# First hidden block of each MLP: second staging buffer, split turn and low-part steps, reordered norm and weight-split work at the layer boundary

A Trainium2 kernel in raw Bass, reviewed for correctness before it was run.

## The reference

~~~python
import math
import jax, jax.numpy as jnp
from jax import lax
import numpy as np
D_MODEL = 2048
BATCH = 1
SEQ = 256
DEPTH = 2
CHUNK = 64
N_MIXERS = 2
N_ATTN_LAYERS = (DEPTH + 1) // 2
N_SGU_LAYERS = DEPTH // 2
HEAD_DIM = 64
N_HEADS = D_MODEL // HEAD_DIM
N_KV_HEADS = 4
GROUP = N_HEADS // N_KV_HEADS
Q_WIDTH = N_HEADS * HEAD_DIM
KV_WIDTH = N_KV_HEADS * HEAD_DIM
QKV_WIDTH = Q_WIDTH + 2 * KV_WIDTH
WINDOW = 128
WINDOW_CHUNKS = WINDOW // CHUNK
BAND = WINDOW_CHUNKS * CHUNK
ROT_DIM = HEAD_DIM // 4
ROPE_THETA = 500000.0
NEG_INF = -1e30
SGU_BLOCK = 128
SGU_WIDTH = D_MODEL
SGU_GROUPS = 8
SGU_GROUP_DIM = SGU_WIDTH // SGU_GROUPS
D_FF = 4 * D_MODEL
NORM_EPS = 1e-6
POS_OFFSET_MAX = 65536
kernel_name = "hybrid_swa_sink_gmlp_trunk"
def rms_norm(x, g):
    xf = x.astype(jnp.float32)
    y = xf * lax.rsqrt(jnp.mean(xf * xf, axis=-1, keepdims=True) + NORM_EPS)
    return (y * g.astype(jnp.float32)).astype(x.dtype)
def partial_rotary(t, cos, sin):
    half = ROT_DIM // 2
    tr = t[..., :ROT_DIM].astype(jnp.float32)
    t1, t2 = tr[..., :half], tr[..., half:]
    rot = jnp.concatenate([t1 * cos - t2 * sin, t2 * cos + t1 * sin], axis=-1)
    return jnp.concatenate([rot.astype(t.dtype), t[..., ROT_DIM:]], axis=-1)
def chunk_band(t):
    parts = []
    for s in range(WINDOW_CHUNKS - 1, -1, -1):
        if s == 0:
            parts.append(t)
        else:
            pad = [(0, 0), (s, 0)] + [(0, 0)] * (t.ndim - 2)
            parts.append(jnp.pad(t[:, :-s], pad))
    return jnp.concatenate(parts, axis=2)
def sliding_window_sink_attention(h, positions, w_qkv, w_o, sinks):
    B, S, _ = h.shape
    n_chunks = S // CHUNK
    qkv = h @ w_qkv
    q = qkv[..., :Q_WIDTH].reshape(B, S, N_HEADS, HEAD_DIM)
    k = qkv[..., Q_WIDTH:Q_WIDTH + KV_WIDTH].reshape(B, S, N_KV_HEADS, HEAD_DIM)
    v = qkv[..., Q_WIDTH + KV_WIDTH:].reshape(B, S, N_KV_HEADS, HEAD_DIM)
    inv_freq = ROPE_THETA ** (-jnp.arange(0, ROT_DIM, 2, dtype=jnp.float32) / ROT_DIM)
    ang = positions.astype(jnp.float32)[..., None] * inv_freq
    cos = jnp.cos(ang)[:, :, None, :]
    sin = jnp.sin(ang)[:, :, None, :]
    q = partial_rotary(q, cos, sin)
    k = partial_rotary(k, cos, sin)
    q = q.reshape(B, n_chunks, CHUNK, N_KV_HEADS, GROUP, HEAD_DIM).astype(jnp.float32)
    kb = chunk_band(k.reshape(B, n_chunks, CHUNK, N_KV_HEADS, HEAD_DIM)).astype(jnp.float32)
    vb = chunk_band(v.reshape(B, n_chunks, CHUNK, N_KV_HEADS, HEAD_DIM)).astype(jnp.float32)
    shift_j = (WINDOW_CHUNKS - 1) - jnp.arange(BAND) // CHUNK
    valid = jnp.arange(n_chunks)[:, None] >= shift_j[None, :]
    scale = 1.0 / math.sqrt(HEAD_DIM)
    scores = jnp.einsum('bcqkgd,bcjkd->bckgqj', q, kb) * scale
    scores = jnp.where(valid[None, :, None, None, None, :], scores, NEG_INF)
    sink = sinks.astype(jnp.float32).reshape(1, 1, N_KV_HEADS, GROUP, 1, 1)
    m = jnp.maximum(jnp.max(scores, axis=-1, keepdims=True), sink)
    p = jnp.exp(scores - m)
    probs = p / (jnp.sum(p, axis=-1, keepdims=True) + jnp.exp(sink - m))
    o = jnp.einsum('bckgqj,bcjkd->bcqkgd', probs, vb)
    o = o.reshape(B, S, Q_WIDTH).astype(h.dtype)
    return o @ w_o
def chunked_spatial_gating(h, w_in, ln_g, ln_b, w_s, b_s):
    B, S, _ = h.shape
    z = jax.nn.gelu(h @ w_in)
    u, v = z[..., :SGU_WIDTH], z[..., SGU_WIDTH:]
    vf = v.astype(jnp.float32)
    mu = jnp.mean(vf, axis=-1, keepdims=True)
    var = jnp.mean(jnp.square(vf - mu), axis=-1, keepdims=True)
    vn = (vf - mu) * lax.rsqrt(var + NORM_EPS) * ln_g.astype(jnp.float32) + ln_b.astype(jnp.float32)
    vn = vn.reshape(B, S // SGU_BLOCK, SGU_BLOCK, SGU_GROUPS, SGU_GROUP_DIM)
    cidx = jnp.arange(SGU_BLOCK) // CHUNK
    mask = cidx[None, :] <= cidx[:, None]
    ws = jnp.where(mask[None], w_s.astype(jnp.float32), 0.0)
    sv = jnp.einsum('gij,bnjgc->bnigc', ws, vn) + b_s.astype(jnp.float32).T[:, :, None]
    gated = u.astype(jnp.float32) * sv.reshape(B, S, SGU_WIDTH)
    return gated.astype(h.dtype) @ w_out_placeholder_guard(w_s, gated) if False else None
def w_out_placeholder_guard(a, b):
    return a
def sgu_mixer(h, w_in, ln_g, ln_b, w_s, b_s, w_out):
    B, S, _ = h.shape
    z = jax.nn.gelu(h @ w_in)
    u, v = z[..., :SGU_WIDTH], z[..., SGU_WIDTH:]
    vf = v.astype(jnp.float32)
    mu = jnp.mean(vf, axis=-1, keepdims=True)
    var = jnp.mean(jnp.square(vf - mu), axis=-1, keepdims=True)
    vn = (vf - mu) * lax.rsqrt(var + NORM_EPS) * ln_g.astype(jnp.float32) + ln_b.astype(jnp.float32)
    vn = vn.reshape(B, S // SGU_BLOCK, SGU_BLOCK, SGU_GROUPS, SGU_GROUP_DIM)
    cidx = jnp.arange(SGU_BLOCK) // CHUNK
    mask = cidx[None, :] <= cidx[:, None]
    ws = jnp.where(mask[None], w_s.astype(jnp.float32), 0.0)
    sv = jnp.einsum('gij,bnjgc->bnigc', ws, vn) + b_s.astype(jnp.float32).T[:, :, None]
    gated = u.astype(jnp.float32) * sv.reshape(B, S, SGU_WIDTH)
    return gated.astype(h.dtype) @ w_out
def squared_relu_mlp(h, w_up, w_down):
    return jnp.square(jax.nn.relu(h @ w_up)) @ w_down
def setup_inputs(seed: int = 0) -> dict:
    key = jax.random.key(seed)
    ks = jax.random.split(key, 16)
    f32 = jnp.float32
    x = jax.random.normal(ks[0], (BATCH, SEQ, D_MODEL), f32)
    offsets = jax.random.randint(ks[1], (BATCH, 1), 0, POS_OFFSET_MAX, dtype=jnp.int32)
    positions = offsets + jnp.arange(SEQ, dtype=jnp.int32)[None, :]
    norm_gains = 1.0 + 0.05 * jax.random.normal(ks[2], (DEPTH, 4, D_MODEL), f32)
    attn_w_qkv = jax.random.normal(ks[3], (N_ATTN_LAYERS, D_MODEL, QKV_WIDTH), f32) * D_MODEL ** -0.5
    attn_w_o = jax.random.normal(ks[4], (N_ATTN_LAYERS, Q_WIDTH, D_MODEL), f32) * Q_WIDTH ** -0.5
    attn_sinks = jax.random.normal(ks[5], (N_ATTN_LAYERS, N_HEADS), f32)
    sgu_w_in = jax.random.normal(ks[6], (N_SGU_LAYERS, D_MODEL, 2 * SGU_WIDTH), f32) * D_MODEL ** -0.5
    sgu_ln_g = 1.0 + 0.05 * jax.random.normal(ks[7], (N_SGU_LAYERS, SGU_WIDTH), f32)
    sgu_ln_b = 0.02 * jax.random.normal(ks[8], (N_SGU_LAYERS, SGU_WIDTH), f32)
    sgu_w_s = jax.random.normal(ks[9], (N_SGU_LAYERS, SGU_GROUPS, SGU_BLOCK, SGU_BLOCK), f32) * SGU_BLOCK ** -0.5
    sgu_b_s = 0.1 * jax.random.normal(ks[10], (N_SGU_LAYERS, SGU_GROUPS, SGU_BLOCK), f32)
    sgu_w_out = jax.random.normal(ks[11], (N_SGU_LAYERS, SGU_WIDTH, D_MODEL), f32) * SGU_WIDTH ** -0.5
    mlp_w_up = jax.random.normal(ks[12], (DEPTH, D_MODEL, D_FF), f32) * D_MODEL ** -0.5
    mlp_w_down = jax.random.normal(ks[13], (DEPTH, D_FF, D_MODEL), f32) * D_FF ** -0.5
    return {"x": x, "positions": positions, "norm_gains": norm_gains,
            "attn_w_qkv": attn_w_qkv, "attn_w_o": attn_w_o, "attn_sinks": attn_sinks,
            "sgu_w_in": sgu_w_in, "sgu_ln_g": sgu_ln_g, "sgu_ln_b": sgu_ln_b,
            "sgu_w_s": sgu_w_s, "sgu_b_s": sgu_b_s, "sgu_w_out": sgu_w_out,
            "mlp_w_up": mlp_w_up, "mlp_w_down": mlp_w_down}
def reference(x, positions, norm_gains, attn_w_qkv, attn_w_o, attn_sinks,
              sgu_w_in, sgu_ln_g, sgu_ln_b, sgu_w_s, sgu_b_s, sgu_w_out,
              mlp_w_up, mlp_w_down):
    h = x
    for i in range(DEPTH):
        g = norm_gains[i]
        j = i // N_MIXERS
        a = rms_norm(h, g[0])
        if i % N_MIXERS == 0:
            a = sliding_window_sink_attention(a, positions, attn_w_qkv[j], attn_w_o[j], attn_sinks[j])
        else:
            a = sgu_mixer(a, sgu_w_in[j], sgu_ln_g[j], sgu_ln_b[j], sgu_w_s[j], sgu_b_s[j], sgu_w_out[j])
        h = h + rms_norm(a, g[1])
        c = squared_relu_mlp(rms_norm(h, g[2]), mlp_w_up[i], mlp_w_down[i])
        h = h + rms_norm(c, g[3])
    return h
_drawn_inputs = setup_inputs
def setup_inputs(seed=0):
    import zlib
    import numpy as np
    out = dict(_drawn_inputs(seed))
    spreads = {}
    factors = {'attn_sinks': 6.809, 'sgu_ln_b': 5.769}
    for name, (base, spread) in spreads.items():
        noise = np.random.default_rng([zlib.crc32(name.encode()), seed]).standard_normal(out[name].shape)
        drawn = base * np.exp(spread * noise) if base else spread * noise
        out[name] = __import__('jax').numpy.asarray(drawn.astype(out[name].dtype))
    for name, factor in factors.items():
        out[name] = (out[name] * factor).astype(out[name].dtype)
    return out
~~~

## The kernel before

This version passed the check below.

Parts that the change does not touch are left out, as marked.

~~~python
import math
from contextlib import ExitStack, contextmanager
import numpy as np
import concourse.bass as bass
from concourse import mybir
F32 = mybir.dt.float32
F32R = mybir.dt.float32r
I32 = mybir.dt.int32
ALU = mybir.AluOpType
ACT = mybir.ActivationFunctionType
AX_X = mybir.AxisListType.X
P = 128
SEQ = 256
TOK = SEQ // P
D = 2048
KB = D // P
COL = 512
NB = D // COL
SLAB_KB = 2
SLAB = SLAB_KB * COL
RAW_SLOTS = 4
SLOTS = 8
LEAD = 3
PAIRS = KB // SLAB_KB // 2
QUARTERS = 4
HEADS, HD, KVH = 32, 64, 4
GROUP = HEADS // KVH
PAIRED = GROUP // 2
CHUNK = 64
ROT = HD // 4
HALF = ROT // 2
THETA = 500000.0
SG = 8
SGD = D // SG
EPS = 1e-6
SCALE = 1.0 / math.sqrt(HD)
UNIT = [(0, 0), (1, 0), (2, 0), (0, 1), (1, 1), (2, 1), (3, 0), (3, 1)]
UNITS = len(UNIT)
B_KV, B_Q, B_WO = 0, 1, 5
B_MLP0 = B_WO + NB
B_V = B_MLP0 + 2 * NB * QUARTERS
B_U, B_OUT = B_V + NB, B_V + 2 * NB
B_MLP1 = B_V + 3 * NB
BLOCKS = B_MLP1 + 2 * NB * QUARTERS
T_MLP0 = 2 * UNITS
T_V = T_MLP0
T_U = T_V + UNITS
T_MLP1 = T_U + UNITS
TWO_PI = 2 * math.pi
# ... lines 50 to 52 left out
ROUNDER = 1.5 * 2.0 ** 23
PI_MAX = float(np.nextafter(np.float32(math.pi), np.float32(0)))
# ... lines 55 to 68 left out
def trunk(nc, x, positions, gains, w_qkv, w_o, sinks, w_in, ln_g, ln_b, w_s, b_s, w_out, w_up, w_down, out):
    ctx = ExitStack()
    with ctx:
        def sb(name, shape, dt=F32):
            return ctx.enter_context(nc.sbuf_tensor(name, shape, dt))
        def bank(name):
            return ctx.enter_context(nc.psum_tensor(name, [P, COL], F32))
        def sem(name):
            return ctx.enter_context(nc.semaphore(name))
# ... lines 78 to 86 left out
        gain = sb("gain", [P, D])
        s = sb("s", [P, TOK, COL])
        work = sb("work", [P, 3072])
        ident = sb("ident", [P, P])
# ... lines 91 to 111 left out
        sink_rows = sb("sink_rows", [P, HEADS])
        neg_sink = sb("neg_sink", [P, KVH, 2, 2])
        mx = sb("mx", [P, 2, PAIRED])
        neg_max = sb("neg_max", [P, 2, PAIRED])
        sink_arg = sb("sink_arg", [P, 2, PAIRED])
        sink_exp = sb("sink_exp", [P, 2, PAIRED])
        p_sum = sb("p_sum", [P, 2, PAIRED])
        den = sb("den", [P, 2, PAIRED])
        r_den = sb("r_den", [P, 2, PAIRED])
        stats = sb("stats", [P, TOK, NB, 6])
        moments = sb("moments", [P, TOK, 2])
        yf = y[:, :, :].rearrange("p t n -> p (t n)")
        k_sb = yf[:, 0:1024].rearrange("p (t n) -> p t n", t=TOK)
        kT = yf[:, 1024:2048].rearrange("p (g n) -> p g n", g=KVH)
        qT = yf[:, 2048:3072].rearrange("p (c h n) -> p c h n", c=4, h=PAIRED)
        k_cur = yf[:, 3072:3072 + SEQ]
        probs = [buf[:, 0:1024].rearrange("p (b n) -> p b n", b=2) for buf in (work, gain)]
        pT = work[:, 1024:2048].rearrange("p (b n) -> p b n", b=2)
        v_band = work[:, 2048:2816].rearrange("p (v n) -> p v n", v=3)
        v_cur = work[:, 2816:3008].rearrange("p (v n) -> p v n", v=3)
        ws_raw = s[:, :, :].rearrange("p t (g n) -> p (t g) n", n=P)
        sT = work[:, 0:4 * SEQ].rearrange("p (k n) -> p k n", k=4)
        lnb = work[:, 0:D]
        wsT = work[:, D:D + SG * P].rearrange("p (g n) -> p g n", g=SG)
        acc = [bank("acc0"), bank("acc1")]
        tb = [bank("t0"), bank("t1")]
        scores = ctx.enter_context(nc.psum_tensor("scores", [P, 2, COL], F32))
        sc = [scores[:, 0, :], scores[:, 1, :]]
        ob = [bank("o0"), bank("o1")]
        junk = ob[1]
        x_landed = [sem(f"x_landed{i}") for i in range(UNITS)]
        gains_landed = sem("gains_landed")
        pos_landed = sem("pos_landed")
        sinks_landed = sem("sinks_landed")
        ws_landed = sem("ws_landed")
        row_landed = [sem(f"row_landed{i}") for i in range(6)]
        slab_landed = [sem(f"slab_landed{i}") for i in range(RAW_SLOTS)]
        out_stored = sem("out_stored")
        consts_made = sem("consts_made")
        zeros_made = sem("zeros_made")
        pos_cast = sem("pos_cast")
        pos_filled = sem("pos_filled")
        hi_made = sem("hi_made")
        lo_made = sem("lo_made")
        slab_used = sem("slab_used")
        half_done = sem("half_done")
        acc_free = sem("acc_free")
        t_filled = sem("t_filled")
        t_hi = sem("t_hi")
        t_lo = sem("t_lo")
        h_ready = sem("h_ready")
        squared = sem("squared")
        s_turned = sem("s_turned")
        b_hi_made = sem("b_hi_made")
# ... lines 166 to 201 left out
        def at_least(eng, sem_, value):
            if not isinstance(value, int) or value > 0:
                eng.wait_ge(sem_, value)
        def product_done(eng, blk, t):
            if t == 0:
                eng.wait_ge(half_done, blk + 1)
            else:
                eng.wait_ge(slab_used, (blk + 1) * (2 * PAIRS))
        def up_index(layer, q, j):
            return (layer * QUARTERS + q) * NB + j
        def b_index(layer, q, j):
            return up_index(layer, q, j) + layer * NB
        def u_index(j):
            return up_index(0, QUARTERS, j)
        def keys(c):
            return (CHUNK, 0) if c == 0 else (2 * CHUNK, (c - 1) * CHUNK)
        def slab_ahead(blk, i):
            i = i + 2 * LEAD
            return (blk, i) if i < 2 * PAIRS else (blk + 1, i - 2 * PAIRS)
        @block.sync
        def _(sp):
            def load_x(n):
                pair, t = UNIT[n]
                f = slice(pair * COL, (pair + 1) * COL)
                sp.dma_start(h[:, t, f], x[0].rearrange("(t p) n -> p t n", p=P)[:, t, f]).then_inc(x_landed[n], 16)
            def load_block(blk, w, col, kb0=0, slabs=range(2 * PAIRS)):
                rows = w.rearrange("(k p) n -> p k n", p=P)
                for i in slabs:
                    at_least(sp, lo_made, blk * (2 * PAIRS) + (i + 1 - RAW_SLOTS))
                    src = rows[:, bass.ds(kb0 + i * SLAB_KB, SLAB_KB), bass.ds(col, COL)]
                    sp.dma_start(w_raw[:, i % RAW_SLOTS, :].rearrange("p (k n) -> p k n", k=SLAB_KB), src
                                 ).then_inc(slab_landed[i % RAW_SLOTS], 16)
            def load_mlp(base, layer):
                for q0, q1 in ((0, 1), (1, QUARTERS)):
                    with sp.Fori(q0, q1) as q:
                        with sp.Fori(0, NB) as j:
                            load_block(q * (2 * NB) + j + base, w_up[layer], q * D + j * COL)
                        with sp.Fori(0, NB) as j:
                            load_block(q * (2 * NB) + j + (base + NB), w_down[layer], j * COL, q * KB)
            for units, slabs in (([0], (0, 2)), ([1], (2, 3)), ([2, 3], (3, 4)), ([4], (4, 6)), ([5, 6, 7], (6, 8))):
                for n in units:
                    load_x(n)
                load_block(B_KV, w_qkv[0], D, slabs=range(*slabs))
            with sp.Fori(0, NB) as j:
                load_block(j + B_Q, w_qkv[0], j * COL)
            with sp.Fori(0, NB) as j:
                load_block(j + B_WO, w_o[0], j * COL)
            load_mlp(B_MLP0, 0)
            with sp.Fori(0, NB) as j:
# ... lines 251 to 263 left out
        def _(pool):
# ... lines 265 to 268 left out
            for i in range(HALF):
                f = float(np.float32(THETA) ** np.float32(-2.0 * i / ROT))
                nc.gpsimd.memset(freq[:, i:i + 1], f).then_inc(consts_made, 1)
            def load_row(n, dst, row):
                pool.dma_start(dst, row.partition_broadcast(P)).then_inc(row_landed[n], 16)
            pool.wait_ge(pt_filled, 2 * KVH)
            load_row(0, gain[:, :], gains[0, 1])
# ... lines 276 to 289 left out
        def _(pe):
            def multiply_slab(blk, x_hi, x_lo, i, t, bank=acc):
                if i == 0 and not (isinstance(blk, int) and blk <= B_Q):
                    pe.wait_ge(acc_free, blk * 2 + (t - 1))
                if t == 0:
                    pe.wait_ge(lo_made, blk * (2 * PAIRS) + (i + 1))
                for k in range(SLAB_KB):
                    kb = i * SLAB_KB + k
# ... lines 298 to 335 left out
            def idle_products(count):
                zeros = b_hi[:, 0:2, :].rearrange("p k n -> p (k n)")
                for _ in range(count):
                    nc.tensor.matmul(ob[1][:, :], lhsT=zeros[:, 0:P], rhs=zeros, start=True, stop=True)
            def first_block(blk, use0, first_layer=False):
                order = [(t, i) for t in range(TOK) for i in range(6)] + [(t, i) for t in range(TOK) for i in (6, 7)]
                units = {0: 2, 2: 3, 4: 4, 6: 5, 8: 6, 10: 7}
# ... lines 343 to 408 left out
            def attend(blk, g, x_hi, x_lo, in_o=False):
# ... lines 410 to 419 left out
                if in_o:
                    steps[2, 1] += [lambda: pe.wait_ge(o_lo, 2 * KVH - 1)]
                    between[3, 0] = lambda: weigh_v(g, 1)
                    steps[3, 0] = [lambda: pe.wait_ge(o_lo, 2 * KVH)]
                plain_block(blk, x_hi, x_lo, steps, between)
            def mlp(base, layer, use0, then):
                def quarter(q, blk, first, then=None, last=False):
                    if first:
                        first_block(blk, use0)
# ... lines 429 to 462 left out
            mlp(B_MLP0, 0, UNITS, T_V)
            first_block(B_V, T_V)
            with pe.Fori(1, NB) as j:
                plain_block(j + B_V, a_hi, a_lo)
# ... lines 467 to 486 left out
            plain_block(B_U, a_hi, a_lo, {
                (0, 0): [transpose_ws], (1, 0): [first_gates], (2, 0): [lambda: gate(1)],
                (3, 0): [lambda: gate(2)], (3, 1): [lambda: gate(3)]})
            with pe.Fori(1, NB) as j:
                plain_block(j + B_U, a_hi, a_lo)
# ... lines 492 to 497 left out
        def _(act):
            def split_slab(blk, i):
                act.wait_ge(slab_landed[i % RAW_SLOTS],
                            blk * (32 * PAIRS // RAW_SLOTS) + 16 * (i // RAW_SLOTS + 1))
                at_least(act, slab_used, blk * (2 * PAIRS) + (i + 1 - SLOTS))
                nc.scalar.activation(w_hi[:, i % SLOTS, :], w_raw[:, i % RAW_SLOTS, :], ACT.Copy).then_inc(hi_made, 1)
            def split_slabs(blk, pair):
                for i in (2 * pair, 2 * pair + 1):
                    split_slab(blk, i)
            def split_next(blk, *slabs):
                for i in slabs:
                    if not (isinstance(blk, int) and blk == BLOCKS - 1 and i + 2 * LEAD >= 2 * PAIRS):
                        split_slab(*slab_ahead(blk, i))
            def split_ahead(blk, pair):
                split_next(blk, 2 * pair, 2 * pair + 1)
            def split_unit(n, use0, norm):
                pair, t = UNIT[n]
# ... lines 515 to 520 left out
            def turned_to_b(n, j):
                act.wait_ge(s_turned, n + 1)
                nc.scalar.activation(b_hi[:, bass.ds(j * 4, 4), :], sT, ACT.Copy).then_inc(b_hi_made, 1)
            def take_root(tok=slice(0, TOK)):
                norms[0] += 1
                act.wait_ge(norm_mean, norms[0])
                nc.scalar.activation(root[:, tok], mean_sq[:, tok], ACT.Sqrt).then_inc(norm_root, 1)
            norms = [0]
            def square_h(t, part):
                f = slice(part * D // 2, (part + 1) * D // 2)
                nc.scalar.activation(b_hi[:, 8 * part + 4 * t:8 * part + 4 * t + 4, :].rearrange("p k n -> p (k n)"),
                                     h[:, t, f], ACT.Square, accum_out=pre_ssq[:, part, t:t + 1]).then_inc(norm_sum, 1)
            def first_block(blk, use0, norm, evac, layer0=False):
                h0 = h_seen[0]
                h_seen[0] += 0 if layer0 else UNITS
                def square(t, part):
                    if layer0:
                        for pair in (2 * part, 2 * part + 1):
                            act.wait_ge(x_landed[UNIT.index((pair, t))], 16)
                    else:
                        act.wait_ge(h_ready, h0 + UNIT.index((2 * part + 1, t)) + 1)
                    square_h(t, part)
                if layer0:
                    split_unit(0, use0, norm)
                    split_slabs(0, 0)
                    split_unit(1, use0, norm)
                    split_slabs(0, 1)
                split_unit(2, use0, norm)
                if layer0:
                    split_slabs(0, 2)
                    act.dma_start(sink_rows[:, :], sinks[0].partition_broadcast(P)).then_inc(sinks_landed, 16)
                else:
                    split_ahead(blk - 1, 3)
                split_unit(3, use0, norm)
                if layer0:
                    split_ahead(blk, 0)
                split_unit(4, use0, norm)
                if not layer0:
                    split_next(blk, 0)
                square(0, 0)
                split_unit(5, use0, norm)
                split_next(blk, 2 if layer0 else 1)
                square(1, 0)
                split_unit(6, use0, norm)
                split_next(blk, 3 if layer0 else 2)
                square(0, 1)
                split_unit(7, use0, norm)
                square(1, 1)
                if not layer0:
                    split_next(blk, 3)
                take_root()
                act.wait_ge(norm_done, norms[0])
                evac(0)
                split_ahead(blk, 2)
                evac(1)
                split_ahead(blk, 3)
            h_seen = [0]
            def read_out(blk, t, dst, func):
                product_done(act, blk, t)
                return nc.scalar.activation(dst, acc[t][:, :], func, scale=r_in[:, t:t + 1])
            def square_y(blk, j, t, n):
                act.wait_ge(acc_free, blk * 2 + (t + 1))
                at_least(act, y_squared, j * TOK + (n + t))
                nc.scalar.activation(junk[:, :], y[:, t, bass.ds(j * COL, COL)], ACT.Square,
                                     accum_out=ssq[:, t, bass.ds(j, 1)]).then_inc(y_squared, 1)
            def product_to_y(base, j, n=None):
                for pair in range(PAIRS):
                    split_ahead(base + j, pair)
                if n is not None:
                    for t in range(TOK):
                        square_y(base + j, j, t, n)
            def last_block(blk, n, then=None):
                for pair in range(PAIRS - 1):
                    split_ahead(blk, pair)
                square_y(blk, NB - 1, 0, n)
                take_root(slice(0, 1))
                if then:
                    split_unit(0, *then)
                    split_unit(1, *then)
                square_y(blk, NB - 1, 1, n)
                take_root(slice(1, 2))
            def mlp(base, layer, use0, n, then):
                def up_tile(blk, t):
                    read_out(blk, t, s[:, t, :], ACT.Relu).then_inc(acc_free, 1)
                    act.wait_ge(acc_free, blk * 2 + (t + 1))
                    nc.scalar.activation(s[:, t, :], s[:, t, :], ACT.Square).then_inc(squared, 1)
                def up_evac(blk):
                    for t in range(TOK):
                        up_tile(blk, t)
                def s_to_b(q, j):
                    turned_to_b(b_index(layer, q, j), j)
                def quarter(q, blk, first, last):
                    if first:
                        first_block(blk, use0, 4 * layer + 2, lambda t: up_tile(blk, t))
                    else:
                        for pair in range(PAIRS):
                            split_ahead(blk, pair)
                        up_evac(blk)
                    with act.Fori(1, NB) as j:
                        split_ahead(blk + j, 0)
                        split_ahead(blk + j, 1)
                        s_to_b(q, j - 1)
                        split_ahead(blk + j, 2)
                        split_ahead(blk + j, 3)
                        up_evac(blk + j)
                    split_ahead(blk + NB, 0)
                    split_ahead(blk + NB, 1)
                    s_to_b(q, NB - 1)
                    split_ahead(blk + NB, 2)
                    split_ahead(blk + NB, 3)
                    if last:
                        for t in range(TOK):
                            square_y(blk + NB, 0, t, n)
                    if last:
                        with act.Fori(1, NB - 1) as j:
                            product_to_y(blk + NB, j, n)
                        last_block(blk + 2 * NB - 1, n, then)
                    else:
                        with act.Fori(1, NB) as j:
                            product_to_y(blk + NB, j)
# ... lines 641 to 651 left out
            def kv_evac(t):
# ... lines 653 to 657 left out
                nc.scalar.activation(v_band[:, 2 * t, :], sc[t][:, 256:512], ACT.Copy, scale=r_in[:, t:t + 1]
                                     ).then_inc(acc_free, 1)
            first_block(B_KV, 0, 0, kv_evac, layer0=True)
            act.wait_ge(angles_made, 1)
            nc.scalar.activation(sincos[:, :, :, :], red[:, :, :, :], ACT.Sin).then_inc(sincos_made, 1)
            def q_evac(blk, t):
                read_out(blk, t, s[:, t, :], ACT.Copy).then_inc(acc_free, 1)
            split_ahead(B_Q, 0)
            split_ahead(B_Q, 1)
            for t in range(TOK):
                act.wait_ge(kt_filled, t + 1)
                nc.scalar.activation(kT[:, :, t * P:(t + 1) * P],
                                     tb[t][:, :].rearrange("p (g n) -> p g n", g=KVH), ACT.Copy
                                     ).then_inc(kt_copied, 1)
            for pair in range(2, PAIRS):
                split_ahead(B_Q, pair)
            for t in range(TOK):
# ... lines 675 to 704 left out
            def attend(blk, g, evac):
                copy_qT(g)
                split_next(blk, 0, 1)
                exponentials(g, 0)
                split_next(blk, 2, 3)
                exponentials(g, 1)
                copy_pT(g, 0)
                split_next(blk, 4)
                split_o(g, 0)
                split_next(blk, 5, 6, 7)
                copy_pT(g, 1)
                if evac:
# ... lines 717 to 730 left out
            def v_tile(j, t):
                read_out(j + B_V, t, y[:, t, bass.ds(j * COL, COL)], ACT.Gelu_apprx_tanh).then_inc(acc_free, 1)
            def v_evac(j):
                for t in range(TOK):
                    v_tile(j, t)
            first_block(B_V, T_V, 4, lambda t: v_tile(0, t))
            with act.Fori(1, NB) as j:
                for pair in range(PAIRS):
                    split_ahead(j + B_V, pair)
                v_evac(j)
            def u_evac(j):
                for t in range(TOK):
                    read_out(j + B_U, t, s[:, t, :], ACT.Gelu_apprx_tanh).then_inc(acc_free, 1)
            split_ahead(B_U, 0)
            take_root()
            act.wait_ge(small_filled, 2)
            for i in range(2):
# ... lines 748 to 752 left out
            nc.scalar.activation(bs_cols[:, :], ob[0][:, 0:SG], ACT.Copy).then_inc(small_copied, 1)
            for pair in range(1, PAIRS):
                split_ahead(B_U, pair)
            u_evac(0)
# ... lines 757 to 776 left out
        def _(dve):
# ... lines 778 to 780 left out
            def split_slab(blk, i):
                dve.wait_ge(hi_made, blk * (2 * PAIRS) + (i + 1))
                nc.vector.tensor_tensor(w_lo[:, i % SLOTS, :], w_raw[:, i % RAW_SLOTS, :],
                                        w_hi[:, i % SLOTS, :].bitcast(F32), ALU.subtract).then_inc(lo_made, 1)
            def split_slabs(blk, pair):
                for i in (2 * pair, 2 * pair + 1):
                    split_slab(blk, i)
            def split_next(blk, *slabs):
                for i in slabs:
                    if not (isinstance(blk, int) and blk == BLOCKS - 1 and i + 2 * LEAD >= 2 * PAIRS):
                        split_slab(*slab_ahead(blk, i))
            def split_ahead(blk, pair):
                split_next(blk, 2 * pair, 2 * pair + 1)
            def split_unit(n, use0, norm):
                pair, t = UNIT[n]
                dve.wait_ge(t_hi, use0 + n + 1)
                for k in range(4):
                    kb = 4 * pair + k
                    tok = slice(t * P, (t + 1) * P)
                    nc.vector.scalar_tensor_tensor(
                        out=a_lo[:, kb, tok], in0=tb[n % 2][:, k * P:(k + 1) * P],
                        scalar=gain_cols[:, norm * KB + kb:norm * KB + kb + 1],
                        in1=a_hi[:, kb, tok].bitcast(F32), op0=ALU.mult, op1=ALU.subtract).then_inc(t_lo, 1)
            def turn_s(dst):
                for src in range(4):
                    part = s[src * 32:src * 32 + 32, :, :].rearrange("p t (k n) -> p k t n", n=P)
                    turned = sT[dst * 32:dst * 32 + 32, :, :].rearrange("p k (t n) -> p k t n", n=P)
                    last = nc.vector.transpose(turned[:, :, :, src * 32:src * 32 + 32],
                                               part[:, :, :, dst * 32:dst * 32 + 32])
                return last
            def turn_to_b(n, j, blk):
                dve.wait_ge(lo_made, blk * (2 * PAIRS) + 4)
                for slab in range(4):
                    last = turn_s(slab)
                    if slab == 3:
                        last.then_inc(s_turned, 1)
                    split_next(blk, slab)
                dve.wait_ge(b_hi_made, n + 1)
                at = (slice(None), bass.ds(j * 4, 4))
                nc.vector.tensor_tensor(b_lo[at], sT, b_hi[at].bitcast(F32), ALU.subtract).then_inc(b_ready, 1)
            def update_h(n, done=h_ready):
                pair, t = UNIT[n]
                f = slice(pair * COL, (pair + 1) * COL)
                last = pair == NB - 1
                nc.vector.scalar_tensor_tensor(out=h[:, t, f], in0=s[:, t, :] if last else y[:, t, f],
                                               scalar=r_out[:, t:t + 1],
                                               in1=h[:, t, f], op0=ALU.mult, op1=ALU.add).then_inc(done, 1)
            def mean(tok=slice(0, TOK)):
                norms[0] += 1
                nc.vector.tensor_scalar(mean_sq[:, tok], sum_sq[:, tok], 1.0 / D, EPS, ALU.mult, ALU.add
                                        ).then_inc(norm_mean, 1)
            def inverse(dst, tok=slice(0, TOK)):
                dve.wait_ge(norm_root, norms[0])
                nc.vector.reciprocal(dst[:, tok], root[:, tok]).then_inc(norm_done, 1)
            def first_block(blk, use0, norm, layer0=False):
                def update(n):
                    if not layer0:
                        update_h(n)
                if layer0:
                    split_unit(0, use0, norm)
                    split_slabs(0, 0)
                    split_unit(1, use0, norm)
                    split_slabs(0, 1)
                split_unit(2, use0, norm)
                if layer0:
                    split_slabs(0, 2)
                else:
                    split_ahead(blk - 1, 3)
                update(4)
                split_unit(3, use0, norm)
                if layer0:
                    split_ahead(blk, 0)
                update(5)
                split_unit(4, use0, norm)
                update(6)
                if not layer0:
                    split_next(blk, 0)
                split_unit(5, use0, norm)
                split_next(blk, 2 if layer0 else 1)
                update(7)
                split_unit(6, use0, norm)
                split_next(blk, 3 if layer0 else 2)
                split_unit(7, use0, norm)
                if not layer0:
                    split_next(blk, 3)
                sums[0] += 2 * TOK
                dve.wait_ge(norm_sum, sums[0])
                link(nc.vector.tensor_tensor(sum_sq[:, :], pre_ssq[:, 0, :], pre_ssq[:, 1, :], ALU.add))
                mean()
                inverse(r_in)
                if layer0:
                    rotary_angles()
                split_ahead(blk, 2)
                split_ahead(blk, 3)
            def tile_to_y(blk, j, add, t):
                dst = y[:, t, bass.ds(j * COL, COL)]
                product_done(dve, blk, t)
                if add:
                    nc.vector.tensor_tensor(dst, acc[t][:, :], dst, ALU.add).then_inc(acc_free, 1)
                else:
                    nc.vector.tensor_copy(dst, acc[t][:, :]).then_inc(acc_free, 1)
            def to_y(blk, j, add):
                for t in range(TOK):
                    tile_to_y(blk, j, add, t)
            def scale_y(j, t, n):
                dst = y[:, t, bass.ds(j * COL, COL)]
                dve.wait_ge(y_squared, j * TOK + (n + t + 1))
                nc.vector.tensor_tensor(dst, dst, gain[:, bass.ds(j * COL, COL)], ALU.mult).then_inc(y_scaled, 1)
            def scale_to_s(blk, t):
                dve.wait_ge(acc_free, 2 * blk + t + 1)
                nc.vector.tensor_tensor(s[:, t, :], y[:, t, D - COL:D], gain[:, D - COL:D], ALU.mult
                                        ).then_inc(y_scaled, 1)
            def product_to_y(blk0, j, add, n=None):
                for pair in range(PAIRS):
                    split_ahead(blk0 + j, pair)
                to_y(blk0 + j, j, add)
                if n is not None:
                    for t in range(TOK):
                        scale_y(j, t, n)
            def finish_y(blk0, add, n, then=None):
                with dve.Fori(1, NB - 1) as j:
                    product_to_y(blk0, j, add, n)
                blk = blk0 + NB - 1
                for pair in range(PAIRS - 1):
                    split_ahead(blk, pair)
                for t in range(TOK):
# ... lines 907 to 909 left out
                    tile_to_y(blk, NB - 1, add, t)
                    if not (t == 1 and then):
                        scale_to_s(blk, t)
                    else:
                        split_unit(1, *then)
                    dve.wait_ge(y_squared, n + 2 * (NB - 1) + t + 1)
                    link(nc.vector.tensor_reduce(sum_sq[:, tok], ssq[:, t, :], AX_X, ALU.add))
                    mean(tok)
                    if t == 1 and then:
                        scale_to_s(blk, t)
                    inverse(r_out, tok)
                    dve.wait_ge(norm_done, norms[0])
                    dve.wait_ge(y_scaled, n + 2 * (NB - 1) + t + 1)
                    for unit in range(3 * t, 3 * t + (3 if t == 0 or not then else 1)):
                        update_h(unit, h_ready if then else out_ready)
                    if not then:
                        update_h(UNIT.index((NB - 1, t)), out_ready)
            def mlp(base, layer, use0, n, then):
                def s_to_b(q, j, blk):
                    dve.wait_ge(squared, up_index(layer, q, j + 1) * TOK)
                    turn_to_b(b_index(layer, q, j), j, blk)
                def quarter(q, blk, first, last):
                    if first:
                        first_block(blk, use0, 4 * layer + 2)
                    else:
                        for pair in range(PAIRS):
                            split_ahead(blk, pair)
                    with dve.Fori(1, NB) as j:
                        s_to_b(q, j - 1, blk + j)
                        split_ahead(blk + j, 2)
                        split_ahead(blk + j, 3)
                    s_to_b(q, NB - 1, blk + NB)
                    split_ahead(blk + NB, 2)
                    split_ahead(blk + NB, 3)
                    to_y(blk + NB, 0, not first)
                    if last:
                        for t in range(TOK):
                            scale_y(0, t, n)
                        finish_y(blk + NB, True, n, then)
                    else:
                        with dve.Fori(1, NB) as j:
                            product_to_y(blk + NB, j, not first)
                quarter(0, base, True, False)
                with dve.Fori(1, QUARTERS - 1) as q:
                    quarter(q, q * (2 * NB) + base, False, False)
                dve.wait_ge(row_landed[1 if layer == 0 else 5], 16)
                quarter(QUARTERS - 1, base + (QUARTERS - 1) * 2 * NB, False, True)
            def rotary_angles():
                dve.wait_ge(consts_made, 2 + HALF)
# ... lines 959 to 965 left out
                link(nc.vector.tensor_scalar(turns[:, :, :, :], turns[:, :, :, :], ROUNDER, None, ALU.subtract))
                for n, part in enumerate((PI_1, PI_2, PI_3)):
                    for i in range(2):
                        last = nc.vector.scalar_tensor_tensor(
                            out=red[:, i], in0=turns[:, i], scalar=-part, in1=ang[:, :, :] if n == 0 else red[:, i],
                            op0=ALU.mult, op1=ALU.add)
                    link(last)
# ... lines 973 to 980 left out
            dve.wait_ge(small_copied, 1)
            first_block(B_KV, 0, 0, layer0=True)
            def rotate(x, tiles, heads):
                t1, t2 = x[:, :, :, 0:HALF], x[:, :, :, HALF:ROT]
                n = tiles.stop - tiles.start
                sin, cos = (sincos[:, i, tiles].unsqueeze(2).to_broadcast([P, n, heads, HALF]) for i in range(2))
                part = [rot[:, i, tiles, 0:heads, :] for i in range(4)]
                nc.vector.tensor_tensor(part[0], t1, cos, ALU.mult)
                nc.vector.tensor_tensor(part[1], t2, sin, ALU.mult)
                nc.vector.tensor_tensor(part[2], t2, cos, ALU.mult)
                link(nc.vector.tensor_tensor(part[3], t1, sin, ALU.mult))
                nc.vector.tensor_tensor(t1, part[0], part[1], ALU.subtract)
                nc.vector.tensor_tensor(t2, part[2], part[3], ALU.add).then_inc(rotated, 1)
            dve.wait_ge(sincos_made, 1)
            dve.wait_ge(qkv_evac, 2)
            rotate(k_sb.rearrange("p t (h d) -> p t h d", h=GROUP), slice(0, TOK), GROUP)
            split_ahead(B_Q, 0)
            dve.wait_ge(acc_free, 2 * B_KV + 2)
            nc.vector.tensor_copy(v_band[0:CHUNK, 1, :], v_band[CHUNK:P, 0, :])
            link(nc.vector.tensor_copy(v_band[CHUNK:P, 1, :], v_band[0:CHUNK, 2, :]))
            for pair in range(1, PAIRS):
                split_ahead(B_Q, pair)
            def rotate_q(blk, t):
                dve.wait_ge(acc_free, blk * 2 + (t + 1))
                rotate(s[:, t:t + 1, :].rearrange("p t (h d) -> p t h d", h=GROUP), slice(t, t + 1), GROUP)
            rotate_q(B_Q, 0)
# ... lines 1007 to 1052 left out
            LINKS = 2 * 4 + TOK
# ... lines 1054 to 1082 left out
            def v_stats(j):
                for t in range(TOK):
                    dve.wait_ge(acc_free, j * 2 + (2 * B_V + t + 1))
                    nc.vector.bn_stats(stats[:, t, bass.ds(j, 1), :].rearrange("p a n -> p (a n)"),
                                       y[:, t, bass.ds(j * COL, COL)]).then_inc(dve_chain, 1)
                    chain.n = chain.n + 1
            v_stats(0)
# ... lines 1090 to 1121 left out
            def apply_gates(j):
                for t in range(TOK):
                    dve.wait_ge(acc_free, j * 2 + (2 * B_U + t + 1))
                    nc.vector.tensor_tensor(s[:, t, :], s[:, t, :], y[:, t, bass.ds(j * COL, COL)], ALU.mult
                                            ).then_inc(gated, 1)
# ... lines 1127 to 1150 left out
INS = ("x", "positions", "norm_gains", "attn_w_qkv", "attn_w_o", "attn_sinks", "sgu_w_in", "sgu_ln_g", "sgu_ln_b",
       "sgu_w_s", "sgu_b_s", "sgu_w_out", "mlp_w_up", "mlp_w_down")
def kernel(**inputs):
# ... lines 1154 to 1157 left out
    for name in INS:
        a = np.ascontiguousarray(inputs[name])
        arrays[f"in_{name}"] = a
        args.append(nc.dram_tensor(f"in_{name}", a.shape, mybir.dt.from_np(a.dtype), kind="ExternalInput").ap())
    out = nc.dram_tensor("out_0", arrays["in_x"].shape, F32, kind="ExternalOutput").ap()
# ... lines 1163 to 1166 left out
~~~

## The change

The first up-projection tile of each MLP is squared into the first 512 columns of `y`, which are free once the residual update has read them. The Scalar engine can then evacuate the second tile into `s` without waiting for the first to be turned. To match, the Vector engine turns the first tile from `y`, runs the weight splits that feed the PE, and only then forms the low part of `b`. In `first_block` the root and reciprocal of the norm move ahead of one weight split, so that the first evacuation starts sooner.

~~~diff
--- before.py
+++ after.py
@@ -129,8 +129,9 @@
         pT = work[:, 1024:2048].rearrange("p (b n) -> p b n", b=2)
         v_band = work[:, 2048:2816].rearrange("p (v n) -> p v n", v=3)
         v_cur = work[:, 2816:3008].rearrange("p (v n) -> p v n", v=3)
         ws_raw = s[:, :, :].rearrange("p t (g n) -> p (t g) n", n=P)
+        s_first = y[:, :, 0:COL]
         sT = work[:, 0:4 * SEQ].rearrange("p (k n) -> p k n", k=4)
         lnb = work[:, 0:D]
         wsT = work[:, D:D + SG * P].rearrange("p (g n) -> p g n", g=SG)
         acc = [bank("acc0"), bank("acc1")]
@@ -565,11 +566,11 @@
                 split_next(blk, 3 if layer0 else 2)
                 square(0, 1)
                 split_unit(7, use0, norm)
                 square(1, 1)
+                take_root()
                 if not layer0:
                     split_next(blk, 3)
-                take_root()
                 act.wait_ge(norm_done, norms[0])
                 evac(0)
                 split_ahead(blk, 2)
                 evac(1)
@@ -599,25 +600,29 @@
                     split_unit(1, *then)
                 square_y(blk, NB - 1, 1, n)
                 take_root(slice(1, 2))
             def mlp(base, layer, use0, n, then):
-                def up_tile(blk, t):
-                    read_out(blk, t, s[:, t, :], ACT.Relu).then_inc(acc_free, 1)
+                def up_tile(blk, t, dst=s):
+                    read_out(blk, t, dst[:, t, :], ACT.Relu).then_inc(acc_free, 1)
                     act.wait_ge(acc_free, blk * 2 + (t + 1))
-                    nc.scalar.activation(s[:, t, :], s[:, t, :], ACT.Square).then_inc(squared, 1)
+                    nc.scalar.activation(dst[:, t, :], dst[:, t, :], ACT.Square).then_inc(squared, 1)
                 def up_evac(blk):
                     for t in range(TOK):
                         up_tile(blk, t)
                 def s_to_b(q, j):
                     turned_to_b(b_index(layer, q, j), j)
                 def quarter(q, blk, first, last):
                     if first:
-                        first_block(blk, use0, 4 * layer + 2, lambda t: up_tile(blk, t))
+                        first_block(blk, use0, 4 * layer + 2, lambda t: up_tile(blk, t, s_first))
+                        for pair in range(PAIRS):
+                            split_ahead(blk + 1, pair)
+                        up_evac(blk + 1)
+                        s_to_b(q, 0)
                     else:
                         for pair in range(PAIRS):
                             split_ahead(blk, pair)
                         up_evac(blk)
-                    with act.Fori(1, NB) as j:
+                    with act.Fori(2 if first else 1, NB) as j:
                         split_ahead(blk + j, 0)
                         split_ahead(blk + j, 1)
                         s_to_b(q, j - 1)
                         split_ahead(blk + j, 2)
@@ -800,25 +805,29 @@
                     nc.vector.scalar_tensor_tensor(
                         out=a_lo[:, kb, tok], in0=tb[n % 2][:, k * P:(k + 1) * P],
                         scalar=gain_cols[:, norm * KB + kb:norm * KB + kb + 1],
                         in1=a_hi[:, kb, tok].bitcast(F32), op0=ALU.mult, op1=ALU.subtract).then_inc(t_lo, 1)
-            def turn_s(dst):
+            def turn_s(dst, values):
                 for src in range(4):
-                    part = s[src * 32:src * 32 + 32, :, :].rearrange("p t (k n) -> p k t n", n=P)
+                    part = values[src * 32:src * 32 + 32, :, :].rearrange("p t (k n) -> p k t n", n=P)
                     turned = sT[dst * 32:dst * 32 + 32, :, :].rearrange("p k (t n) -> p k t n", n=P)
                     last = nc.vector.transpose(turned[:, :, :, src * 32:src * 32 + 32],
                                                part[:, :, :, dst * 32:dst * 32 + 32])
                 return last
-            def turn_to_b(n, j, blk):
+            def turn(blk, values=s):
                 dve.wait_ge(lo_made, blk * (2 * PAIRS) + 4)
                 for slab in range(4):
-                    last = turn_s(slab)
+                    last = turn_s(slab, values)
                     if slab == 3:
                         last.then_inc(s_turned, 1)
                     split_next(blk, slab)
+            def low_of_b(n, j):
                 dve.wait_ge(b_hi_made, n + 1)
                 at = (slice(None), bass.ds(j * 4, 4))
                 nc.vector.tensor_tensor(b_lo[at], sT, b_hi[at].bitcast(F32), ALU.subtract).then_inc(b_ready, 1)
+            def turn_to_b(n, j, blk):
+                turn(blk)
+                low_of_b(n, j)
             def update_h(n, done=h_ready):
                 pair, t = UNIT[n]
                 f = slice(pair * COL, (pair + 1) * COL)
                 last = pair == NB - 1
@@ -860,17 +869,17 @@
                 update(7)
                 split_unit(6, use0, norm)
                 split_next(blk, 3 if layer0 else 2)
                 split_unit(7, use0, norm)
-                if not layer0:
-                    split_next(blk, 3)
                 sums[0] += 2 * TOK
                 dve.wait_ge(norm_sum, sums[0])
                 link(nc.vector.tensor_tensor(sum_sq[:, :], pre_ssq[:, 0, :], pre_ssq[:, 1, :], ALU.add))
                 mean()
                 inverse(r_in)
                 if layer0:
                     rotary_angles()
+                else:
+                    split_next(blk, 3)
                 split_ahead(blk, 2)
                 split_ahead(blk, 3)
             def tile_to_y(blk, j, add, t):
                 dst = y[:, t, bass.ds(j * COL, COL)]
@@ -930,12 +939,17 @@
                     turn_to_b(b_index(layer, q, j), j, blk)
                 def quarter(q, blk, first, last):
                     if first:
                         first_block(blk, use0, 4 * layer + 2)
+                        dve.wait_ge(squared, up_index(layer, 0, 1) * TOK)
+                        turn(blk + 1, s_first)
+                        split_ahead(blk + 1, 2)
+                        split_ahead(blk + 1, 3)
+                        low_of_b(b_index(layer, 0, 0), 0)
                     else:
                         for pair in range(PAIRS):
                             split_ahead(blk, pair)
-                    with dve.Fori(1, NB) as j:
+                    with dve.Fori(2 if first else 1, NB) as j:
                         s_to_b(q, j - 1, blk + j)
                         split_ahead(blk + j, 2)
                         split_ahead(blk + j, 3)
                     s_to_b(q, NB - 1, blk + NB)
~~~

## The check

The check is the build for the chip, then a run in the instruction-level simulator with its race detector on. The run must end, and the outputs must be finite and agree with the reference within bounds. The ways it can end:

A. it passes
B. a data race: two accesses to the same memory (SBUF, PSUM or DRAM) that nothing orders, a PSUM bank conflict among them
C. a semaphore race: a wait that different increments can meet, or an increment or clear that is not ordered with a wait and can change what the wait sees
D. deadlock or hang: instructions wait on each other for ever, whether the build finds the cycle, the simulator stops, or the run times out
E. NaN or inf turns up in an output or on the way
F. wrong values: finite, but they differ from the reference by more than the check allows
G. a read of memory that was never written or still holds another tile's data, or an access out of bounds
H. the build refuses the kernel: no space, an operand or instruction that the hardware rules do not allow, or a check of the builder such as low-precision accumulation
I. the chip stops the program with an error

## The review, before the run

**`s_first = y[:, :, 0:COL]`.** The old readers are the Vector engine's `update_h` for units 0 and 3. ACT writes here only after `square(1, 1)` has waited for `h_ready` at `h0 + 8`, which covers all eight updates. ACT's in-place Square follows its own `acc_free` wait. The Vector engine waits for `squared` at `up_index(layer, 0, 1) * TOK`, which is 2 in layer 0 and 34 in layer 1, and both match the increments. The next writer is `to_y(blk + NB, 0, ...)`, a copy in this quarter, after the `s_turned` and `b_hi_made` chain. Safe.

**`s`.** `up_evac(blk + 1)` overwrites `s` before `s_to_b(q, 0)`. The last readers were `update_h` units 6 and 7, covered by the same `h_ready` wait, and the first turn no longer reads `s`. Safe.

**Norm order.** ACT runs squares, `take_root`, slab (blk+1, 1), then the `norm_done` wait. The Vector engine runs `mean`, `inverse`, then the same slab. The PE needs slabs (blk, 6) and (blk, 7) to finish the block, and both are split earlier. No cycle.

**Slab counts.** After `first_block` both engines stand at (blk+1, 5). ACT then splits (blk+1, 6) to (blk+2, 5). The Vector engine does the same eight: four inside `turn`, four in the two `split_ahead` calls. The load of (blk+2, 5) needs `lo_made` through (blk+2, 1), made inside `turn`. `up_evac(blk + 1)` needs only slabs of blk+1. `low_of_b` waits for a copy that ACT issues after that evacuation, and nothing before that copy needs `low_of_b`. Both `Fori` loops start at 2, so the totals of `s_turned`, `b_hi_made` and `b_ready` are unchanged. No deadlock found.

**Shapes.** `y[:, :, 0:COL]` has the shape of `s`, with a token step of 2048 instead of 512. The transpose patterns keep their dimensions.

**`sT`, the place that deserves the least trust.** The Vector engine writes it in `turn_s`. ACT reads it in `turned_to_b`, and the Vector engine reads it in `low_of_b`. ACT's read is ordered before the next turn by `b_hi_made`. The Vector engine's own read relied on the first line of the turn:

`dve.wait_ge(lo_made, blk * (2 * PAIRS) + 4)`

In the old order the low-part subtraction came before `split_ahead(blk - 1, 2)`, which makes counts `blk*8+3` and `blk*8+4`. Waiting for `+4` therefore proved that the subtraction had finished. The wait has no other visible purpose.

In the new first quarter the order is `turn(blk + 1, s_first)`, `split_ahead(blk + 1, 2)`, `split_ahead(blk + 1, 3)`, `low_of_b(...)`. The splits bring `lo_made` to `(blk+2)*8+6` before the subtraction is issued. Trip j = 2 then calls `turn(blk + 2)`, whose threshold is `(blk+2)*8+4`, already reached by work older than the subtraction.

The `squared` wait in front of it does not help. ACT squares tile 1 before the `b_hi` copy that releases `low_of_b`. So `b_lo = sT - b_hi` is followed by transposes that overwrite `sT` with no semaphore between them. `b_ready` is incremented by the subtraction, but the Vector engine does not wait for it here.

An in-order pipe may well read before the next instruction writes, so values could come out right. The Trainium skill ("VectorE: DVE Perf Modes") says the drain between Vector instructions is not a data-visibility fence, though its measured cases are read-after-write. The kernel also orders harmless same-engine conflicts: `square_y` waits for `y_squared` before rewriting `junk`. That and the `lo_made` wait suggest that the detector wants such pairs ordered. The remaining doubt is whether it exempts a write after a read on one engine.

**Numerics.** The arithmetic is unchanged and nothing unwritten is read.

A 34%, B 58%, C 2%, D 3%, E 0.5%, F 1%, G 0.5%, H 1%, I 0%.

Forecast: B.

## The result

The version failed with a data race.

~~~text
RaceCondition: Single-core race (core 0)
WRITE(work) without proper synchronization with prior op READ(work) which is DVE instruction #378, but this WRITE is only synchronized with DVE instructions through #375.
Prior Instruction I-9804 : DVE TensorTensor wait:S[b_hi_made]>=1 out=[dt.float32r@b_lo_set:[[4096, 128], [1, 1024]]] in=[dt.float32@work_set:[[3072, 128], [1, 1024]], dt.float32@b_hi_set:[[4096, 128], [1, 1024]]] op=AluOpType.subtract  update:S[b_ready]++1
Current Instruction I-9820 : DVE StreamTranspose wait:S[lo_made]>=R[DVE_tmp_9817] out=[dt.float32@work_set:[[3072, 32], [128, 8], [1, 32]]] in=[dt.float32@s_set:[[1024, 32], [128, 4], [512, 2], [1, 32]]] 
~~~

## The repair

A later version passed the same check. Against the failing version:

~~~diff
--- before.py
+++ after.py
@@ -939,18 +939,19 @@
                     turn_to_b(b_index(layer, q, j), j, blk)
                 def quarter(q, blk, first, last):
                     if first:
                         first_block(blk, use0, 4 * layer + 2)
                         dve.wait_ge(squared, up_index(layer, 0, 1) * TOK)
                         turn(blk + 1, s_first)
                         split_ahead(blk + 1, 2)
                         split_ahead(blk + 1, 3)
                         low_of_b(b_index(layer, 0, 0), 0)
+                        dve.wait_ge(b_ready, b_index(layer, 0, 1))
                     else:
                         for pair in range(PAIRS):
                             split_ahead(blk, pair)
                     with dve.Fori(2 if first else 1, NB) as j:
                         s_to_b(q, j - 1, blk + j)
                         split_ahead(blk + j, 2)
                         split_ahead(blk + j, 3)
                     s_to_b(q, NB - 1, blk + NB)
                     split_ahead(blk + NB, 2)
~~~

## Why

The fault lies in the new order of the Vector engine's first quarter, together with a wait that kept its old threshold.

`turn` writes `sT`, a view of `work`. `low_of_b` reads `sT` in the subtraction that makes `b_lo`. The next turn overwrites `sT`, and the one wait in it that could order it after that read is `dve.wait_ge(lo_made, blk * (2 * PAIRS) + 4)`. The Vector engine raises `lo_made` itself, once for each weight split. The wait therefore proves the subtraction done only if the split that reaches the threshold was issued after the subtraction.

**Before the change.** For block 10, `turn_to_b` issued the splits inside the turn, then the subtraction, then `split_ahead(blk + j, 2)`. That last call covers slabs 2 and 3 of block 11, so it raises `lo_made` to 91 and 92. The next turn has `blk` = 11 and waits for 11 × 8 + 4 = 92. That value came after the subtraction.

**After the change.** `B_MLP0` is 9. The call `turn(blk + 1, s_first)` issues the splits of block 10 slabs 6 and 7 and block 11 slabs 0 and 1, which brings `lo_made` to 90. The two `split_ahead` calls add block 11 slabs 2 to 5, raising it to 91, 92, 93 and 94. Only then does `low_of_b(b_index(layer, 0, 0), 0)` issue the subtraction.

The loop starts at j = 2. Its turn waits for 92, which the second of those four splits supplies. Two more splits and the subtraction lie beyond that point.

**The message shows the same count.** The subtraction is DVE #378. Counting back, #377 is the split that reaches 94, #376 reaches 93 and #375 reaches 92. The tool says the write is synchronised "only" through #375.

The prior instruction's `wait:S[b_hi_made]>=1` is n + 1 with n = 0, so it is layer 0's first tile. The current instruction reads `s_set` and takes its `lo_made` threshold from a register, so it is a turn inside the `Fori`. At j = 3 the threshold would be 100, supplied by splits issued after the subtraction, so the trip is j = 2.

The `squared` wait before the turn does not close the gap. On the Scalar engine, `up_evac(blk + 1)` supplies the fourth increment before `s_to_b(q, 0)` makes the copy that releases the subtraction.

**The repair.** It is one line after `low_of_b`: `dve.wait_ge(b_ready, b_index(layer, 0, 1))`. The subtraction increments `b_ready` on completion. The target is 1 in layer 0 and 21 in layer 1, which is that subtraction's index plus one. The Vector engine cannot enter the loop, and so cannot reach the next write of `sT`, until the read has finished.

This is a real ordering edge, so it cures the race. Later trips need nothing more, because `split_ahead(blk + j, 2)` still follows the subtraction there.

The repair has no other line. The staging of the first tile in `y`, the moved `take_root` and the moved `split_next(blk, 3)` all remain in the version that passed, so they were not the cause.

**Not settled.** The failing run printed only the layer 0 case. Layer 1 runs the same code, but its race is not shown. Whether any value came out wrong is also not shown.

## On a chip

Nothing shown settles whether a chip would be harmed: an overwritten `sT` would put wrong values in `b_lo`, but only if a transpose's write overtook the subtraction's reads. The Trainium skill ("VectorE: DVE Perf Modes") says that a following Vector instruction which is not held may start before the earlier one has finished. Its measured stale-data hazards between instructions are reads of data just written; a write over data just read is not among them, so harm is possible in principle and its likelihood is not known.

## The review in hindsight

The forecast was right in both letter and place. The step that decided it was setting the threshold against the new issue order: "whose threshold is `(blk+2)*8+4`, already reached by work older than the subtraction." Asking what the `lo_made` wait was for, when the same engine raises that semaphore, turned a harmless-looking line into the guard of `sT`.

The review also checked the `squared` wait and rejected it for the right reason.

Its open doubt was whether the detector exempts a write after a read on one engine. The message answers that: both instructions are DVE instructions, and the pair was reported. The review had already found supporting evidence in the kernel's other waits on its own engine.

## What to carry to other kernels

When work is moved within one engine's stream, list every wait on a semaphore that the same engine raises, and ask which earlier instruction each wait is meant to prove finished. A fixed count proves at most the work issued up to the increment that reaches it, so moving an instruction past that increment removes that edge though no wait was edited. This detector reported a write after a read on one engine, so program order alone did not count as synchronisation. Here a wait on the moved instruction's own completion semaphore, placed before the next write of the buffer, restored the order.
